# Host-side repacking of the input, modulation and output projection weights into per-partition contiguous slabs, with single-transfer loads and new landing counts

A Trainium2 kernel in raw Bass, reviewed for correctness before it was run.

## The reference

~~~python
import math
import jax, jax.numpy as jnp
from jax import lax
import numpy as np
D_MODEL = 1024
BATCH = 1
SEQ = 1024
DEPTH = 2
DEC_BATCH = 8
DEC_SEQ = 16
PAST_LEN = 512
CHUNK = 64
QBLOCK = 128
EPS = 1e-6
NEG = -1e30
CONV_W = 256
CONV_K = 3
MLA_HEADS = 4
Q_LORA = 256
KV_LORA = 128
QK_NOPE = 128
QK_ROPE = 64
V_HEAD = 128
MLA_W = MLA_HEADS * V_HEAD
MLA_THETA = 10000.0
MLA_SCALE = (QK_NOPE + QK_ROPE) ** -0.5
SWA_HEADS = 4
SWA_KV_HEADS = 2
SWA_G = SWA_HEADS // SWA_KV_HEADS
SWA_HD = 64
SWA_W = SWA_HEADS * SWA_HD
WINDOW = 128
SWA_CACHE = WINDOW - CHUNK
SWA_THETA = 150000.0
D_MIX = CONV_W + MLA_W + SWA_W
IN_SIZES = (CONV_W, CONV_W, CONV_W, CONV_W,
            Q_LORA, KV_LORA, QK_ROPE, MLA_W,
            SWA_HEADS * SWA_HD, SWA_KV_HEADS * SWA_HD, SWA_KV_HEADS * SWA_HD, SWA_W)
D_IN = sum(IN_SIZES)
kernel_name = "hybrid_stream_conv_mla_swasink_step"
def _split_points():
    pts, acc = [], 0
    for s in IN_SIZES[:-1]:
        acc += s
        pts.append(acc)
    return pts
def rmsnorm(x, g):
    x32 = x.astype(jnp.float32)
    y = x32 * lax.rsqrt(jnp.mean(x32 * x32, axis=-1, keepdims=True) + EPS)
    return (y * g.astype(jnp.float32)).astype(x.dtype)
def rope(x, pos, theta):
    half = x.shape[-1] // 2
    inv = theta ** (-jnp.arange(half, dtype=jnp.float32) / half)
    ang = pos.astype(jnp.float32)[:, None] * inv[None, :]
    shape = (ang.shape[0],) + (1,) * (x.ndim - 3) + (half,)
    cos = jnp.cos(ang).reshape(shape)
    sin = jnp.sin(ang).reshape(shape)
    x1 = x[..., :half].astype(jnp.float32)
    x2 = x[..., half:].astype(jnp.float32)
    return jnp.concatenate([x1 * cos - x2 * sin, x1 * sin + x2 * cos], axis=-1).astype(x.dtype)
def causal_conv3(u, buf, w):
    T = u.shape[1]
    ua = jnp.concatenate([buf.astype(u.dtype), u], axis=1)
    y = w[0] * ua[:, 0:T] + w[1] * ua[:, 1:T + 1] + w[2] * ua[:, 2:T + 2]
    return y, ua[:, -(CONV_K - 1):]
def mla_attention(q_nope, q_rope, k_nope, k_rope, v, mask):
    s = (jnp.einsum('bqhd,bkhd->bhqk', q_nope, k_nope)
         + jnp.einsum('bqhd,bkd->bhqk', q_rope, k_rope)).astype(jnp.float32) * MLA_SCALE
    if mask is not None:
        s = jnp.where(mask[None, None], s, NEG)
    p = jax.nn.softmax(s, axis=-1)
    return jnp.einsum('bhqk,bkhd->bqhd', p.astype(v.dtype), v)
def sink_attention(q, k, v, sink, mask):
    s = jnp.einsum('bnqhgd,bnkhd->bnhgqk', q, k).astype(jnp.float32) * (q.shape[-1] ** -0.5)
    if mask is not None:
        s = jnp.where(mask[None, :, None, None], s, NEG)
    sk = sink.astype(jnp.float32).reshape(SWA_KV_HEADS, SWA_G)[None, None, :, :, None, None]
    m = jnp.maximum(jnp.max(s, axis=-1, keepdims=True), sk)
    p = jnp.exp(s - m)
    p = p / (jnp.sum(p, axis=-1, keepdims=True) + jnp.exp(sk - m))
    return jnp.einsum('bnhgqk,bnkhd->bnqhgd', p.astype(v.dtype), v)
def hybrid_layer(x, c, pos, norm_g, w_mod, b_mod, w_in, conv_w, q_norm_g, kv_norm_g,
                 w_uq, w_ukv, swa_sink, w_out, past):
    B, T, _ = x.shape
    mod = jax.nn.silu(c) @ w_mod + b_mod
    shift, scale, gate = jnp.split(mod, 3, axis=-1)
    h = rmsnorm(x, norm_g) * (1.0 + scale[:, None]) + shift[:, None]
    z = h @ w_in
    (cv_h, cv_b, cv_c, cv_g, m_q, m_kv, m_kr, m_g, s_q, s_k, s_v, s_g) = jnp.split(z, _split_points(), axis=-1)
    buf = jnp.zeros((B, CONV_K - 1, CONV_W), x.dtype) if past is None else past[0]
    cy, conv_state = causal_conv3(cv_c * cv_h, buf, conv_w)
    out_conv = cv_b * cy * jax.nn.silu(cv_g)
    cq = rmsnorm(m_q, q_norm_g)
    qm = (cq @ w_uq).reshape(B, T, MLA_HEADS, QK_NOPE + QK_ROPE)
    q_nope = qm[..., :QK_NOPE]
    q_rope = rope(qm[..., QK_NOPE:], pos, MLA_THETA)
    ckv = rmsnorm(m_kv, kv_norm_g)
    krope = rope(m_kr, pos, MLA_THETA)
    if past is None:
        ckv_all, kr_all = ckv, krope
    else:
        ckv_all = jnp.concatenate([past[1].astype(ckv.dtype), ckv], axis=1)
        kr_all = jnp.concatenate([past[2].astype(krope.dtype), krope], axis=1)
    kv = (ckv_all @ w_ukv).reshape(B, ckv_all.shape[1], MLA_HEADS, QK_NOPE + V_HEAD)
    k_nope, v_mla = kv[..., :QK_NOPE], kv[..., QK_NOPE:]
    if past is None:
        nb = T // QBLOCK
        qn_b = jnp.moveaxis(q_nope.reshape(B, nb, QBLOCK, MLA_HEADS, QK_NOPE), 1, 0)
        qr_b = jnp.moveaxis(q_rope.reshape(B, nb, QBLOCK, MLA_HEADS, QK_ROPE), 1, 0)
        key_chunk = jnp.arange(T) // CHUNK
        def one_block(args):
            qn, qr, i = args
            q_chunk = (i * QBLOCK + jnp.arange(QBLOCK)) // CHUNK
            mask = key_chunk[None, :] <= q_chunk[:, None]
            return mla_attention(qn, qr, k_nope, kr_all, v_mla, mask)
        o = lax.map(one_block, (qn_b, qr_b, jnp.arange(nb)))
        o_mla = jnp.moveaxis(o, 0, 1).reshape(B, T, MLA_W)
    else:
        o_mla = mla_attention(q_nope, q_rope, k_nope, kr_all, v_mla, None).reshape(B, T, MLA_W)
    out_mla = o_mla * jax.nn.silu(m_g)
    q = rope(s_q.reshape(B, T, SWA_HEADS, SWA_HD), pos, SWA_THETA)
    k = rope(s_k.reshape(B, T, SWA_KV_HEADS, SWA_HD), pos, SWA_THETA)
    v = s_v.reshape(B, T, SWA_KV_HEADS, SWA_HD)
    if past is None:
        nc = T // CHUNK
        qb = q.reshape(B, nc, CHUNK, SWA_KV_HEADS, SWA_G, SWA_HD)
        kc = k.reshape(B, nc, CHUNK, SWA_KV_HEADS, SWA_HD)
        vc = v.reshape(B, nc, CHUNK, SWA_KV_HEADS, SWA_HD)
        pad = ((0, 0), (1, 0), (0, 0), (0, 0), (0, 0))
        k_band = jnp.concatenate([jnp.pad(kc, pad)[:, :nc], kc], axis=2)
        v_band = jnp.concatenate([jnp.pad(vc, pad)[:, :nc], vc], axis=2)
        valid = (jnp.arange(nc)[:, None] > 0) | (jnp.arange(2 * CHUNK)[None, :] >= CHUNK)
        o_swa = sink_attention(qb, k_band, v_band, swa_sink, valid[:, None, :]).reshape(B, T, SWA_W)
        swa_k_state, swa_v_state = k[:, T - SWA_CACHE:], v[:, T - SWA_CACHE:]
    else:
        k_all = jnp.concatenate([past[3].astype(k.dtype), k], axis=1)[:, None]
        v_all = jnp.concatenate([past[4].astype(v.dtype), v], axis=1)[:, None]
        qb = q.reshape(B, 1, T, SWA_KV_HEADS, SWA_G, SWA_HD)
        o_swa = sink_attention(qb, k_all, v_all, swa_sink, None).reshape(B, T, SWA_W)
        swa_k_state, swa_v_state = k, v
    out_swa = o_swa * jax.nn.silu(s_g)
    out = jnp.concatenate([out_conv, out_mla, out_swa], axis=-1) @ w_out
    x = x + gate[:, None] * out
    return x, (conv_state, ckv, krope, swa_k_state, swa_v_state)
def setup_inputs(seed: int = 0) -> dict:
    key = jax.random.key(seed)
    ks = jax.random.split(key, 21)
    def nrm(k, shape, scale):
        return jax.random.normal(k, shape, jnp.float32) * scale
    return {
        "x_prompt": nrm(ks[0], (BATCH, SEQ, D_MODEL), 1.0),
        "x_sample": nrm(ks[1], (DEC_BATCH, DEC_SEQ, D_MODEL), 1.0),
        "c_prompt": nrm(ks[2], (BATCH, D_MODEL), 1.0),
        "c_sample": nrm(ks[3], (DEC_BATCH, D_MODEL), 1.0),
        "cache_conv": nrm(ks[4], (DEPTH, DEC_BATCH, CONV_K - 1, CONV_W), 1.0),
        "cache_mla_ckv": nrm(ks[5], (DEPTH, DEC_BATCH, PAST_LEN, KV_LORA), 1.0),
        "cache_mla_krope": nrm(ks[6], (DEPTH, DEC_BATCH, PAST_LEN, QK_ROPE), 1.0),
        "cache_swa_k": nrm(ks[7], (DEPTH, DEC_BATCH, SWA_CACHE, SWA_KV_HEADS, SWA_HD), 1.0),
        "cache_swa_v": nrm(ks[8], (DEPTH, DEC_BATCH, SWA_CACHE, SWA_KV_HEADS, SWA_HD), 1.0),
        "norm_g": 1.0 + nrm(ks[9], (DEPTH, D_MODEL), 0.05),
        "w_mod": nrm(ks[10], (DEPTH, D_MODEL, 3 * D_MODEL), D_MODEL ** -0.5),
        "b_mod": nrm(ks[11], (DEPTH, 3 * D_MODEL), 0.01),
        "w_in": nrm(ks[12], (DEPTH, D_MODEL, D_IN), D_MODEL ** -0.5),
        "conv_w": nrm(ks[13], (DEPTH, CONV_K, CONV_W), CONV_K ** -0.5),
        "q_norm_g": 1.0 + nrm(ks[14], (DEPTH, Q_LORA), 0.05),
        "kv_norm_g": 1.0 + nrm(ks[15], (DEPTH, KV_LORA), 0.05),
        "w_uq": nrm(ks[16], (DEPTH, Q_LORA, MLA_HEADS * (QK_NOPE + QK_ROPE)), Q_LORA ** -0.5),
        "w_ukv": nrm(ks[17], (DEPTH, KV_LORA, MLA_HEADS * (QK_NOPE + V_HEAD)), KV_LORA ** -0.5),
        "swa_sink": nrm(ks[18], (DEPTH, SWA_HEADS), 1.0),
        "w_out": nrm(ks[19], (DEPTH, D_MIX, D_MODEL), D_MIX ** -0.5),
        "final_norm_g": 1.0 + nrm(ks[20], (D_MODEL,), 0.05),
    }
def reference(x_prompt, x_sample, c_prompt, c_sample, cache_conv, cache_mla_ckv, cache_mla_krope,
              cache_swa_k, cache_swa_v, norm_g, w_mod, b_mod, w_in, conv_w, q_norm_g, kv_norm_g,
              w_uq, w_ukv, swa_sink, w_out, final_norm_g):
    past_len = cache_mla_ckv.shape[2]
    pos_p = jnp.arange(x_prompt.shape[1], dtype=jnp.int32)
    pos_s = past_len + jnp.arange(x_sample.shape[1], dtype=jnp.int32)
    xp, xs = x_prompt, x_sample
    st_p, st_s = [], []
    for i in range(DEPTH):
        xp, sp = hybrid_layer(xp, c_prompt, pos_p, norm_g[i], w_mod[i], b_mod[i], w_in[i], conv_w[i],
                              q_norm_g[i], kv_norm_g[i], w_uq[i], w_ukv[i], swa_sink[i], w_out[i], None)
        past = (cache_conv[i], cache_mla_ckv[i], cache_mla_krope[i], cache_swa_k[i], cache_swa_v[i])
        xs, ss = hybrid_layer(xs, c_sample, pos_s, norm_g[i], w_mod[i], b_mod[i], w_in[i], conv_w[i],
                              q_norm_g[i], kv_norm_g[i], w_uq[i], w_ukv[i], swa_sink[i], w_out[i], past)
        st_p.append(sp)
        st_s.append(ss)
    y_prompt = rmsnorm(xp, final_norm_g)
    y_sample = rmsnorm(xs, final_norm_g)
    conv_p = jnp.stack([s[0] for s in st_p])
    conv_s = jnp.stack([s[0] for s in st_s])
    ckv_p = jnp.stack([s[1] for s in st_p])
    ckv_s = jnp.stack([s[1] for s in st_s])
    kr_p = jnp.stack([s[2] for s in st_p])
    kr_s = jnp.stack([s[2] for s in st_s])
    sk_p = jnp.stack([s[3] for s in st_p])
    sk_s = jnp.stack([s[3] for s in st_s])
    sv_p = jnp.stack([s[4] for s in st_p])
    sv_s = jnp.stack([s[4] for s in st_s])
    return (y_prompt, y_sample, conv_p, conv_s, ckv_p, ckv_s, kr_p, kr_s, sk_p, sk_s, sv_p, sv_s)
_drawn_inputs = setup_inputs
def setup_inputs(seed=0):
    import zlib
    import numpy as np
    out = dict(_drawn_inputs(seed))
    spreads = {}
    factors = {'cache_mla_krope': 3.418, 'q_norm_g': 8.0, 'swa_sink': 8.0}
    for name, (base, spread) in spreads.items():
        noise = np.random.default_rng([zlib.crc32(name.encode()), seed]).standard_normal(out[name].shape)
        drawn = base * np.exp(spread * noise) if base else spread * noise
        out[name] = __import__('jax').numpy.asarray(drawn.astype(out[name].dtype))
    for name, factor in factors.items():
        out[name] = (out[name] * factor).astype(out[name].dtype)
    return out
~~~

## The kernel before

This version passed the check below.

Parts that the change does not touch are left out, as marked.

~~~python
import numpy as np
import concourse.bass as bass
from concourse import mybir
F32 = mybir.dt.float32
F32R = mybir.dt.float32r
BF16 = mybir.dt.bfloat16
ACT = mybir.ActivationFunctionType
ALU = mybir.AluOpType
AX = mybir.AxisListType
P = 128
D = 1024
KD = D // P
DEPTH = 2
SEQ, NB, TS = 1024, 8, 16
NTOK = SEQ + NB * TS
TILES = NTOK // P
ST = TILES - 1
PAST = 512
BLK = 384
NBLK = NTOK // BLK
D_IN = 2752
EPS = 1e-6
NEG = -1e30
HEADS = 4
MLA_SCALE = (128 + 64) ** -0.5
SWA_SCALE = 64 ** -0.5
CH = 64
CONVW = 256
KV_KR, Q_LAT, SK_SV, S_Q, S_G, M_G0, M_G1, CV_H, CV_C, CV_B, CV_G = range(11)
PAIRS = [(1280, 192), (1024, 256), (2240, 256), (1984, 256), (2496, 256), (1472, 256), (1728, 256),
         (0, 256), (512, 256), (256, 256), (768, 256)]
NIN, NOUT = 2 * len(PAIRS), KD
ORDER_B = (6, 7, 2, 3, 4, 5, 0, 1)
NSUM = NIN + 2 * NOUT
NSPLIT = NIN + NOUT + 2
TILES_A = 6
COLS_A = TILES_A * P
ACT_CHUNKS = [c for c in range(NIN) if c // 2 in (KV_KR, Q_LAT, S_Q, S_G, M_G0, M_G1, CV_G) or c == 2 * SK_SV]
SPLIT_AFTER = S_G + 1
N_SHIFT_SCALE, N_GATE = 8, 4
def plan_loads(last):
    loads = [("in", i) for i in range(2, len(PAIRS))] + [("uq", 0), ("ukv", 0)]
    loads += [("gate", i) for i in range(N_GATE)]
    loads += [] if last else [("next", i) for i in range(N_SHIFT_SCALE)]
    slots = [n % 2 for n in range(len(loads))]
    outs = [("out", i) for i in range(NOUT // 2)]
    slots += [(len(loads) + n) % 2 for n in range(len(outs))]
    loads += outs + [("again", 0)]
    slots.append(slots[-2])
    if not last:
        loads += [("after", 0), ("after", 1)]
        slots += [0, 1]
    landed, plan = [0, 0], {}
    for x, slot in zip(loads, slots):
        landed[slot] += 16 * {"out": 3, "again": 3}.get(x[0], 2 if x in (("in", CV_H), ("next", 0)) else 1)
        plan[x] = (slot, landed[slot])
    plan[("in", 0)], plan[("in", 1)] = (0, 0), (1, 0)
    return loads, plan, landed
V_G, V_BMOD, V_QG, V_KVG, V_CONV, V_ROWS = 0, 8, 32, 34, 35, 41
V_SINK = V_ROWS + 2 * 2 * NB
V_ALL = V_SINK + 2 * HEADS
SLOTS = 8
SPLIT_FROM = 3
PAIRS_S = NB // 2
def plan_attention():
    groups, job, unit = [], 0, 0
    def add(kind, idx, jobs, keys):
        nonlocal job, unit
        units = len(keys)
        groups.append(dict(kind=kind, idx=idx, jobs=list(range(job, job + jobs)), keys=keys,
                           units=list(range(unit, unit + units))))
        job += jobs
# ... lines 73 to 78 left out
GROUPS, NJOBS, NUNITS = plan_attention()
GROUP_OF = {j: g for g in GROUPS for j in g["jobs"]}
UNIT_OF = {n: g for g in GROUPS for n in g["units"]}
COPIER = [n % 2 for n in range(NUNITS)]
COPIES = [COPIER[:n + 1].count(COPIER[n]) for n in range(NUNITS)]
LAST = len(GROUPS) - 1
MOD_AT = {(1, 1): 0, (2, 1): 1, (3, 1): 2, (3, 3): 3, (4, 1): 4, (4, 3): 5, (5, 1): 6, (5, 3): 7, (6, 1): 8,
          (6, 4): 9, (7, 1): 10, (7, 4): 11}
LOCAL_FROM = 2 * CV_H - 2
OWN_KEYS = CH + TS
def slot_of(j):
    g = GROUP_OF[j]
    i = g["jobs"].index(j)
    if g["kind"] == "mla_p":
        return ((2, 3, 6, 7), (4, 5, 0, 1))[g["idx"] % 2][i]
    return 2 + g["idx"] % 2
SLOT_FREE = {}
# ... lines 96 to 98 left out
def plan_steps():
    steps, done, row = [], {"exp": -1, "norm": -1, "turn": -1, "scores": -1}, None
    def put(what, i):
        steps.append((what, i))
        if what in done:
            done[what] = i
# ... lines 105 to 113 left out
    def scores():
        g = GROUP_OF[done["scores"] + 1]
        if g["kind"] == "mla_p" and g["idx"] >= SPLIT_FROM and g["jobs"][0] == done["scores"] + 1:
            put("stack_q", g["idx"])
        put("scores", done["scores"] + 1)
# ... lines 119 to 126 left out
    for gi, g in enumerate(GROUPS):
# ... lines 128 to 135 left out
        for q, n in enumerate(units):
            if q == 0:
# ... lines 138 to 141 left out
                put("copy", n)
                if gi and GROUPS[gi - 1]["kind"] == "mla_p":
                    put("up", gi - 1)
            else:
# ... lines 146 to 176 left out
STEPS = plan_steps()
N_STORES = 5
DVE_STEPS, ACT_STEPS = 196, 50
class Signal:
    def __init__(self, nc, name, per, first=0):
        self.sem, self.per, self.name, self.first = nc.alloc_semaphore(name), per, name, first
    def at(self, layer, k):
        return layer * self.per + k + self.first
class Lane:
    def __init__(self, eng, layer, own=None):
        self.eng, self.layer, self.own, self.count = eng, layer, own, {}
    def link(self, ins, sig=None):
        sig = sig or self.own
        ins.then_inc(sig.sem, 1)
        begun = sig.per - sig.first if self.layer == -1 else 0
        self.count[sig.name] = self.count.get(sig.name, begun) + 1
        self.eng.wait_ge(sig.sem, sig.at(self.layer, self.count[sig.name]))
def build(nc, io):
    H_AT, X_AT, G_AT, RAW_AT, SPL_AT, TAB_AT, ZT_AT, SM_AT = (
        0, 73728, 115200, 152064, 168448, 184832, 194048, 203424)
    base = -(-nc.sbuf_base // 32) * 32
    def at(name, off, shape, dt=F32):
        return nc.alloc_sbuf_tensor_at(name, shape, dt, offset=base + off)
    h_hi = at("h_hi", H_AT, [P, KD, NTOK], F32R)
    h_lo = at("h_lo", H_AT + 36864, [P, KD, NTOK], F32R)
    scaled = at("scaled", H_AT + 36864, [P, KD, NTOK])
    x = at("x", X_AT, [P, KD, NTOK])
    vectors = at("vectors", X_AT + 36864, [P, V_ALL])
    cq = at("cq", X_AT, [P, 2, NTOK])
    ckvT = at("ckvT", X_AT + 9216, [P, NTOK])
    ckv = at("ckv", X_AT + 13824, [P, TILES, P])
    krT = at("krT", X_AT + 18432, [P, NTOK])
    sqT = at("sqT", X_AT + 23040, [P, 2, NTOK])
    skT = at("skT", X_AT + 32256, [P, NTOK])
    sv = at("sv", X_AT + 36864, [P, TILES, P])
    ckv_c = [at(f"ckv_c{i}", a, [P, 2, 4, P]) for i, a in enumerate((X_AT, X_AT + 32256, H_AT + 24576, H_AT + 28672))]
    mix = at("mix", G_AT, [P, KD, NTOK])
    tok = at("tok", G_AT, [P, TILES, D])
    raw = at("raw", RAW_AT, [P, 2, KD, 256])
    w_hi = [at(f"w_hi{s}", SPL_AT + 8192 * s, [P, KD, P], F32R) for s in range(2)]
    w_lo = [at(f"w_lo{s}", SPL_AT + 8192 * s + 4096, [P, KD, P], F32R) for s in range(2)]
    for s in range(4):
        w_hi.append(at(f"w_hi{2 + s}", G_AT + 8192 * s, [P, KD, P], F32R))
        w_lo.append(at(f"w_lo{2 + s}", G_AT + 8192 * s + 4096, [P, KD, P], F32R))
    sq_a = [at(f"sq_a{i}", ZT_AT + 3072 * i, [P, COLS_A]) for i in range(3)]
    sq_b = [at(f"sq_b{i}", a, [P, BLK]) for i, a in enumerate((G_AT + 32768, G_AT + 34304, X_AT + 38400))]
    tmp_s = at("tmp_s", G_AT + 35840, [P, P])
    ytok = at("ytok", H_AT, [P, 2, KD, NTOK])
    w_uqr = at("w_uqr", RAW_AT + 8192, [P, 2, 2 * P])
    modrow0 = at("modrow0", H_AT + 34816, [P, 2, 256])
    modrow = at("modrow", H_AT + 72704, [P, 256])
    w_uv = at("w_uv", ZT_AT + 4608, [P, HEADS, P])
    w_qkT = at("w_qkT", RAW_AT, [P, HEADS, 3 * P])
    w_ukT, w_uqT = w_qkT[:, :, 0:P], w_qkT[:, :, P:3 * P]
    crow = at("crow", SPL_AT, [1 + NB, D])
# ... lines 232 to 238 left out
    UW = 2 + SEQ + NB * (TS + 2)
    u = at("u", ZT_AT, [P, 2, UW])
    mq = at("mq", SPL_AT, [P, 2, HEADS, P])
    probs_lo = at("probs_lo", H_AT, [P, 6, 1024])
    probs_hi = at("probs_hi", X_AT + 23040, [P, 2, 1024])
    qa = at("qa", H_AT + 24576, [P, HEADS, NTOK])
    qr = at("qr", H_AT + 43008, [P, 2, NTOK])
    pT = at("pT", H_AT + 52224, [P, 3, 512])
    oL = at("oL", H_AT + 58368, [P, 2, HEADS, P])
    ckvT_c = [at(f"ckvT_c{i}", a, [P, 2, 512])
              for i, a in enumerate((H_AT + 62464, H_AT + 66560, H_AT + 32768, H_AT + 36864))]
    krT_c = [at(f"krT_c{i}", a, [P, 512])
             for i, a in enumerate((X_AT + 4096, X_AT + 6144, H_AT + 43008, H_AT + 45056))]
    sk_s = at("sk_s", X_AT + 32256, [P, NB, OWN_KEYS])
    sq_s = at("sq_s", X_AT + 17408, [P, NB, 2 * TS])
# ... lines 254 to 258 left out
    def sm(name, shape, dt=F32):
        size = int(np.prod(shape[1:])) * (2 if dt == BF16 else 4)
        t = at(name, small[0], shape, dt)
        small[0] += -(-size // 32) * 32
# ... lines 263 to 288 left out
    assert base + small[0] <= nc.sbuf_usable_end, (base + small[0], nc.sbuf_usable_end)
    ckv_hi = at("ckv_hi", TAB_AT, [P, NTOK], F32R)
    ckv_lo = at("ckv_lo", TAB_AT + 4608, [P, NTOK], F32R)
    kr_hi = at("kr_hi", SPL_AT, [P, NTOK], F32R)
    kr_lo = at("kr_lo", SPL_AT + 4608, [P, NTOK], F32R)
    qa_hi = [at(f"qa_hi{i}", a, [P, HEADS, P], F32R) for i, a in enumerate((ZT_AT, X_AT + 36864))]
    qa_lo = [at(f"qa_lo{i}", a, [P, HEADS, P], F32R) for i, a in enumerate((ZT_AT + 6656, X_AT + 38912))]
    qst = [at(f"qst{i}", a, [P, 2, 2, P], F32R) for i, a in enumerate((SPL_AT + 9216, H_AT + 70656))]
    qr_lo = at("qr_lo", SPL_AT + 11264, [P, 2, P], F32R)
    masks_f = at("masks_f", ZT_AT, [8, masks.shape[1]])
    own8, block_mask, half_rows, band_mask = masks[:, 0:P], masks[:, P:2 * P], masks[:, 2 * P:3 * P], masks[:, 3 * P:]
    psum = nc.alloc_psum_tensor("psum", [P, 8, 512], F32)
    modw = [[at(f"modw{half}{i}", H_AT + 18432 * half + 36864 * i, [P, 4, 2, 512]) for i in range(2)] for half in range(2)]
    xT = nc.dram_tensor("xT_scratch", (P, KD, NTOK), F32).ap()
    def sg(name, per=0, first=0):
        return Signal(nc, name, per, first)
    plans = {last: plan_loads(last) for last in (False, True)}
    w_in = [sg(f"weights_landed{s}", plans[False][2][s], 16) for s in range(2)]
    vec_in = sg("vectors_landed", 16, 16)
    tab_in = sg("rope_table_landed", 16 * 3, 16)
    sws_in = sg("sample_local_keys_and_values_landed", 16 * (3 + NB))
    svh_in = sg("swa_values_half_a_tile_early_landed", 64)
    mlc_in = [sg(f"mla_cache_landed{b}", 16 * 3) for b in range(PAIRS_S)]
    x_in = [sg(f"residual_landed{s}", 16) for s in range(2)]
    x_out_a = sg("residual_blocks_0_1_stored", 16 * KD, 16)
# ... lines 314 to 322 left out
    scaled_x = sg("x_scaled", 2 * NBLK, 4)
    gate_mm = sg("gate_summed", N_GATE)
    row_c = sg("modulation_row_copied", N_GATE + N_SHIFT_SCALE)
    row_T = sg("modulation_row_turned", N_GATE + N_SHIFT_SCALE)
    gate_c = sg("gate_copied", N_GATE)
    next_mm = sg("next_modulation_summed", N_SHIFT_SCALE)
    next_c = sg("next_modulation_copied", N_SHIFT_SCALE)
    mod_v = sg("modulation_ready", 1, 1)
    h_smp = sg("h_sample_modulated", 2)
# ... lines 332 to 388 left out
    s_tok = [sg(f"tokens_landed{i}") for i in range(3)]
    s_modw = [[sg(f"first_modulation_landed{half}{i}") for i in range(2)] for half in range(2)]
    s_ssq = sg("token_squares_summed")
    s_row = sg("first_modulation_rows_summed")
# ... lines 393 to 411 left out
    def blk(n):
        return slice(n * BLK, (n + 1) * BLK)
    def spread(ap, n):
        return ap.unsqueeze(2).broadcast_to([ap.shape[0], ap.shape[1], n])
    def tile(t):
        return slice(t * P, (t + 1) * P)
    def y_bank(t, half):
        return (0, 1, 3, 4, 6, 7)[2 * (t - TILES_A) + half] if t >= TILES_A else (0, 1, 3, 4)[(2 * t + half) % 4]
    def y_half(t, half):
        return ytok[:, half, t, 0:512] if t < KD else ytok[:, half, 0, 512:1024]
    HALVES = (slice(0, 64), slice(64, 128))
    QUADS = [(0, 32), (32, 0), (64, 96), (96, 64)]
    def w_slot(c):
        return c % 2 if c < NIN else (0, 1, 2, 3, 4, 5, 0, 1, 2, 3)[c - NIN]
    def w_views(c, last, load=None):
        if c >= NIN:
            k = c - NIN
            s = plans[last][1][("out", k // 2) if k < NOUT else ("again", 0)]
            src = raw[:, s[0], :, (c % 2) * P:(c % 2 + 1) * P]
            return s, src, lambda w: w[:, :, :]
        pair = c // 2
        s = plans[last][1][load or ("in", pair)]
        r = raw[:, s[0], :, :]
        if pair == KV_KR and c % 2 == 1:
            src = r[:, :, 128:192].unsqueeze(2).broadcast_to([P, KD, 2, 64])
            return s, src, lambda w: w[:, :, :].rearrange("p k (a d) -> p k a d", a=2)
        if pair in (S_Q, S_G):
            g = c % 2
            src = r.rearrange("p k (a g d) -> p k g a d", a=2, g=2)[:, :, g]
            return s, src, lambda w: w[:, :, :].rearrange("p k (a d) -> p k a d", a=2)
        return s, r[:, :, (c % 2) * P:(c % 2 + 1) * P], lambda w: w[:, :, :]
    def job_width(j):
        g = GROUP_OF[j]
        return P * len(g["keys"]) if g["kind"] == "mla_p" else 640
    def s_view(j):
        return psum[:, 2 * (j % 2):2 * (j % 2) + 2, :].rearrange("p a b -> p (a b)")[:, 0:job_width(j)]
    def probs(j):
        s = slot_of(j)
        return probs_lo[:, s, :] if s < 6 else probs_hi[:, s - 6, :]
    def p_view(j):
        return probs(j)[:, 0:job_width(j)]
# ... lines 453 to 455 left out
    with nc.Block() as block:
        @block.sync
        def _(sp):
            sp.dma_start(ident[:], io["c_ident"]).then_inc(s_const.sem, 16)
            sp.dma_start(masks_f[:], io["c_masks"]).then_inc(s_const.sem, 16)
            sp.dma_start(crow[0:1, :], io["c_prompt"]).then_inc(s_c.sem, 16)
            sp.dma_start(crow[1:1 + NB, :], io["c_sample"]).then_inc(s_c.sem, 16)
            xp = io["x_prompt"].rearrange("b (t p) d -> p (b t) d", p=P)
            for i, (a, b) in enumerate(((0, 4), (4, 8))):
                sp.dma_start(tok[:, a:b, :], xp[:, a:b, :]).then_inc(s_tok[i].sem, 16)
            sp.dma_start(tok[:, ST, :], io["x_sample"].rearrange("b t d -> (b t) d")).then_inc(s_tok[2].sem, 16)
            def load_pair(layer, i, slot):
                c0, w = PAIRS[i]
                src = io["w_in"][layer].rearrange("(k p) n -> p k n", p=P)[:, :, c0:c0 + w]
                for ks in ((slice(4, 8), slice(0, 4)) if i == CV_H else (slice(0, KD),)):
                    sp.dma_start(raw[:, slot, ks, 0:w], src[:, ks]).then_inc(w_in[slot].sem, 16)
            def load_vectors(layer):
                sp.dma_start(vectors[:], io["vectors"][layer]).then_inc(vec_in.sem, 16)
            load_vectors(0)
            for half in range(2):
                src = io["w_mod"][0].rearrange("(k p) n -> p k n", p=P)
                for i in range(2):
                    for a in range(2):
                        at_ = D * a + 512 * half
                        sp.dma_start(modw[half][i][:, :, a, :], src[:, 4 * i:4 * i + 4, at_:at_ + 512])\
                            .then_inc(s_modw[half][i].sem, 16)
                load_pair(0, half, half)
            sp.dma_start(tab[:], io["c_rope"][0]).then_inc(tab_in.sem, 16)
            sp.wait_ge(s_xa.sem, TILES)
            sp.wait_ge(s_xv.sem, TILES)
            sp.dma_start(xT[:, :, 0:COLS_A], x[:, :, 0:COLS_A]).then_inc(x_out_a.sem, 16)
            sp.dma_start(xT[:, :, COLS_A:], x[:, :, COLS_A:]).then_inc(x_out_b.sem, 16)
            def layer(L, last):
                lane = Lane(sp, L)
                loads, plan, _ = plans[last]
                def free(x):
                    kind, i = x
                    if kind in ("in", "out", "again"):
                        sp.wait_ge(lo_w.sem, lo_w.at(lane.layer, 2 * i + {"in": 0, "out": NIN, "again": NIN + NOUT}[kind]))
                    elif kind == "uq":
                        sp.wait_ge(qr_mm.sem, qr_mm.at(lane.layer, 2 * NBLK))
                    elif kind == "ukv":
                        sp.wait_ge(mq_mm.sem, mq_mm.at(lane.layer, 2))
                    elif kind == "gate":
                        sp.wait_ge(gate_mm.sem, gate_mm.at(lane.layer, i + 1))
                    else:
                        sp.wait_ge(next_mm.sem, next_mm.at(lane.layer, i + 1))
                def load(x):
                    kind, i = x
                    slot = plan[x][0]
                    before = [y for y in [("in", 0), ("in", 1)] + loads[:loads.index(x)] if plan[y][0] == slot][-1]
                    free(before)
                    sem = w_in[slot].sem
                    if kind in ("gate", "next"):
                        lm, col = (L, 2 * D + 256 * i) if kind == "gate" else (L + 1, 256 * i)
                        src = io["w_mod"][lm].rearrange("(k p) n -> p k n", p=P)[:, :, col:col + 256]
                        for ks in ((slice(4, 8), slice(0, 4)) if col == 0 else (slice(0, KD),)):
                            sp.dma_start(raw[:, slot, ks], src[:, ks]).then_inc(sem, 16)
                    elif kind == "in":
                        load_pair(L, i, slot)
                    elif kind == "after":
                        load_pair(L + 1, i, slot)
                    elif kind == "ukv":
                        sp.dma_start(w_qkT[:], io["w_qkT"][L]).then_inc(sem, 16)
                    elif kind == "uq":
                        sp.dma_start(w_uqr[:], io["w_uqr"][L]).then_inc(sem, 16)
                    else:
                        cols = slice(256 * i, 256 * i + 256)
                        src = io["w_out"][L, 0:768].rearrange("(k p) n -> p k n", p=P)[:, :, cols]
                        for kv in range(2):
                            src2 = io["w_out"][L, 768 + 128 * kv:896 + 128 * kv].rearrange(
                                "(g p) n -> p g n", g=2)[:, :, cols]
                            sp.dma_start(raw[HALVES[kv], slot, 6:8, :], src2).then_inc(sem, 16)
                        sp.dma_start(raw[:, slot, 0:6, :], src).then_inc(sem, 16)
                def rope_table(which, used):
                    sp.wait_ge(roped.sem, roped.at(lane.layer, used))
                    sp.dma_start(tab[:], io["c_rope"][which]).then_inc(tab_in.sem, 16)
                def cache(b):
                    if b == 0:
                        sp.wait_ge(qa_mm.sem, qa_mm.at(lane.layer, HEADS * NBLK))
                    elif b == 1:
                        sp.wait_ge(outs.sem, outs.at(lane.layer, 16 * N_STORES))
                    else:
                        sp.wait_ge(q_lo.sem, q_lo.at(lane.layer, ST - SPLIT_FROM))
                    sp.dma_start(ckvT_c[b][:], io["cache_mla_ckvT"][L, b]).then_inc(mlc_in[b].sem, 16)
                    sp.dma_start(krT_c[b][:], io["cache_mla_kropeT"][L, b]).then_inc(mlc_in[b].sem, 16)
                    sp.dma_start(ckv_c[b][:], io["cache_mla_ckv"][L, b]).then_inc(mlc_in[b].sem, 16)
                for x_ in loads[:len(PAIRS) - 2]:
                    load(x_)
                    if x_ == ("in", S_Q):
                        rope_table(1, 1)
                    elif x_ == ("in", CV_H):
                        sp.wait_ge(svt_c.sem, svt_c.at(lane.layer, 3))
                        for i, w in enumerate((4, 3)):
# ... lines 550 to 572 left out
                sp.dma_start(w_uv[:], io["w_uv"][L]).then_inc(w_uv_in.sem, 16)
                when = {("gate", r) if r < N_GATE else ("next", r - N_GATE): gi + q / 16 for (gi, q), r in MOD_AT.items()}
                when.update({("uq", 0): -2, ("ukv", 0): -3})
                todo = [(at_, cache, b) for b, at_ in enumerate((-1, -0.9, ST - 2.7, ST - 2.7))]
                for x_ in [x for x in loads if x[0] in ("gate", "next") or x in (("out", 0), ("out", 1))]:
                    slot = plan[x_][0]
                    before = [y for y in loads[:loads.index(x_)] if plan[y][0] == slot][-1]
                    todo.append((when[before], load, x_))
                for _, do, what in sorted(todo, key=lambda e: e[0]):
                    do(what)
                load(("out", 2))
# ... lines 584 to 589 left out
                if last:
                    sp.dma_start(fing[:], io["final_norm_g"].unsqueeze(0).broadcast_to([P, D])).then_inc(s_fing.sem, 16)
                    load(("again", 0))
                    return
                load_vectors(L + 1)
                load(("again", 0))
                sp.dma_start(tab[:], io["c_rope"][0]).then_inc(tab_in.sem, 16)
                for k in range(KD):
# ... lines 598 to 609 left out
            for t in range(TILES):
                sp.wait_ge(s_yv.sem, 2 * t + 2)
                dst = (io["y_sample"].rearrange("b t d -> (b t) d") if t == ST
                       else io["y_prompt"][0, tile(t), :])
                src = ytok[:, :, t, 0:512] if t < KD else ytok[:, :, 0, 512:1024]
                sp.dma_start(dst.rearrange("p (a c) -> p a c", a=2), src).then_inc(s_out.sem, 16)
            sp.wait_ge(s_out.sem, 16 * TILES)
            sp.wait_ge(outs.sem, outs.at(DEPTH, 0))
# ... lines 618 to 662 left out
        def _(pe):
# ... lines 664 to 724 left out
            mm.then_inc(s_cT.sem, 1)
            pe.wait_ge(s_cT.sem, 2)
            before = Lane(pe, -1)
            pe.wait_ge(s_xa.sem, TILES)
            pe.wait_ge(s_xv.sem, TILES)
            strips = ident[:].rearrange("p (i c) -> p i c", c=32)[:, :, 0:1 + NB]
            for half in range(2):
                for k in range(KD):
                    if k % 4 == 0:
                        pe.wait_ge(s_modw[half][k // 4].sem, 32)
                    for i in range(4):
                        mm = pe.matmul(psum[32 * i:32 * i + 32, half, 0:256], cT[:, k, :],
                                       modw[half][k // 4][:, k % 4, i // 2, 256 * (i % 2):256 * (i % 2) + 256],
                                       start=(k == 0), stop=(k == KD - 1))
                mm.then_inc(s_row.sem, 1)
                if half == 0:
                    x_spread(before, 0)
                    x_spread(before, 1)
                pe.wait_ge(s_rowc.sem, half + 1)
                for j in range(2):
                    mm = pe.matmul(psum[:, 4 + half, 4 * (1 + NB) * j:4 * (1 + NB) * (j + 1)].rearrange("p (i c) -> p i c", i=4),
                                   modrow0[:, half, tile(j)], strips, start=True, stop=True)
                mm.then_inc(s_mod.sem, 1)
            pe.sem_inc(z_done.sem, 1)
            def layer(L, last):
                lane = Lane(pe, L)
                plan = plans[last][1]
                def modulation(kind, i, sig):
                    s, count = plan[(kind, i)]
                    pe.wait_ge(w_in[s].sem, w_in[s].at(lane.layer, count))
                    for k in range(KD):
                        strip = slice(32 * (k % 4), 32 * (k % 4) + 32)
                        mm = pe.matmul(psum[strip, 7, 0:256], cT[:, k, :], raw[:, s, k, :],
                                       start=(k < 4), stop=(k >= 4))
                    mm.then_inc(sig.sem, 1)
                def products(w, blocks, ks):
                    for n, bank in blocks:
                        for k in ks:
                            for i, (w_, h) in enumerate(((w_hi[w], h_hi), (w_lo[w], h_hi), (w_hi[w], h_lo))):
                                mm = pe.matmul(psum[:, bank, 0:BLK], w_[:, k, :], h[:, k, blk(n)],
# ... lines 765 to 770 left out
                HALF_K = (range(0, 4), range(4, 8))
# ... lines 772 to 853 left out
                def local_scores(t):
# ... lines 855 to 859 left out
                    if t == ST:
                        pe.wait_ge(sws_in.sem, sws_in.at(lane.layer, 16 * (3 + NB)))
                        pe.wait_ge(own_k.sem, own_k.at(lane.layer, 1))
                        for b in range(NB):
                            i, strip = b // 4, slice(32 * (b % 4), 32 * (b % 4) + 32)
                            for kv, half in enumerate(HALVES):
                                mm = pe.matmul(local_s[strip, kv, P * i:P * i + OWN_KEYS],
                                               sq_s[half, b, :], sk_s[half, b, :],
                                               start=True, stop=True)
                    for i in range(2 if t < ST else 0):
                        for a in range(2):
                            first = t * P - CH if t and a == 0 else t * P
                            w = P if t or a else CH
                            q = slice(t * P + CH * a, t * P + CH * a + CH)
                            for kv, half in enumerate(HALVES):
                                to = local_s[HALVES[a], kv, P * i:P * i + P]
                                mm = pe.matmul(to[:, 0:w], sqT[half, i, q], skT[half, first:first + w],
                                               start=True, stop=True)
# ... lines 878 to 917 left out
                def query_weights(k):
                    if k == 0:
                        s, count = plan[("ukv", 0)]
                        pe.wait_ge(w_in[s].sem, w_in[s].at(lane.layer, count))
                    pe.wait_ge(turn_c.sem, turn_c.at(lane.layer, 2 + k))
                    for h in range(HEADS):
# ... lines 924 to 946 left out
                s_uq, count = plan[("uq", 0)]
                pe.wait_ge(w_in[s_uq].sem, w_in[s_uq].at(lane.layer, count))
                def q_rope(m):
                    n, j = divmod(m, 2)
# ... lines 951 to 1121 left out
        def _(act):
# ... lines 1123 to 1154 left out
            for k in range(3):
                square_b(before, k, k)
            act.wait_ge(w_in[0].sem, w_in[0].at(0, 0))
            for c in range(2):
                _, src, view = w_views(c, False)
# ... lines 1160 to 1168 left out
            def layer(L, last):
                lane = Lane(act, L, act_step)
                def split_w(c, load=None):
                    (s, count), src, view = w_views(c, last, load)
                    act.wait_ge(w_in[s].sem, w_in[s].at(lane.layer, count))
                    lane.link(act.activation(view(w_hi[w_slot(c)]), src, ACT.Copy), hi_w)
                def rotate(src, pick, sig):
                    for i, (a, b) in enumerate(QUADS):
                        ins = act.activation(pick(rot[a:a + 32, :]), src[b:b + 32], ACT.Copy)
# ... lines 1178 to 1378 left out
        def _(dve):
# ... lines 1380 to 1383 left out
            for strip in range(2, 4):
                dve.wait_ge(s_pick.sem, strip - 1)
                dve.tensor_tensor(pick[:], pick[:], ident[:, 32 * strip:32 * strip + 1 + NB], ALU.add)\
                    .then_inc(s_pick.sem, 1)
# ... lines 1388 to 1430 left out
            def x_scale(lane, n, half):
# ... lines 1432 to 1439 left out
                if n == NBLK - 1:
# ... lines 1441 to 1446 left out
                    lane.link(dve.tensor_tensor(xs, xs, each(mod[:, 0, ks, 1:]), ALU.add), h_smp)
            def lo(lane, n, half, src, count):
                ks = slice(4 * half, 4 * half + 4)
                dve.wait_ge(hi_h.sem, hi_h.at(lane.layer, count))
# ... lines 1451 to 1487 left out
            def layer(L, last):
# ... lines 1489 to 1534 left out
                for c in range(NIN):
# ... lines 1536 to 1555 left out
                    elif pair in (KV_KR, SK_SV, S_Q):
                        dve.wait_ge(tab_in.sem, tab_in.at(lane.layer, 0 if pair == KV_KR else 16))
                        out = {KV_KR: krT[:], SK_SV: skT[:], S_Q: sqT[:, j, :]}[pair]
                        tt(b3(out), z, b3(tab[:, 0, :]), ALU.mult, sig=z_dve)
# ... lines 1560 to 1658 left out
                for what, i in STEPS:
# ... lines 1660 to 1687 left out
                    elif what == "mod" and (i < N_GATE or not last):
                        if i < N_GATE:
                            dve.wait_ge(gate_mm.sem, gate_mm.at(lane.layer, i + 1))
                        else:
                            dve.wait_ge(next_mm.sem, next_mm.at(lane.layer, i - N_GATE + 1))
                        cp(modrow[:], psum[:, 7, 0:256], sig=row_c)
                    elif what == "modT" and (i < N_GATE or not last):
                        turned_rows += 1
                        dve.wait_ge(row_T.sem, row_T.at(lane.layer, turned_rows))
                        sums = psum[:, 7, 0:2 * (1 + NB)].rearrange("p (k c) -> p k c", k=2)
                        if i < N_GATE:
                            m = i
                            tt(mod[:, 2, 2 * m:2 * m + 2], sums,
                               spread(vec[:, V_BMOD + 16 + 2 * m:V_BMOD + 18 + 2 * m], 1 + NB), ALU.add, sig=gate_c)
                        else:
                            m = i - N_GATE
                            cp(mod[:, m // 4, 2 * (m % 4):2 * (m % 4) + 2], sums, sig=next_c)
                for n in range(NBLK):
# ... lines 1706 to 1782 left out
_OUTS = [("y_prompt", (1, 1024, 1024)), ("y_sample", (8, 16, 1024)),
         ("conv_stateT", (2, 128, 2, 18)), ("mla_ckvT", (2, 128, 1152)), ("mla_kropeT", (2, 64, 1152)),
         ("swa_kT", (2, 128, 192)), ("swa_v", (2, 128, 2, 128))]
_INS = ["x_prompt", "x_sample", "c_prompt", "c_sample", "cache_conv", "cache_mla_ckv", "cache_mla_krope",
        "cache_swa_k", "cache_swa_v", "norm_g", "w_mod", "b_mod", "w_in", "conv_w", "q_norm_g", "kv_norm_g",
        "w_uq", "w_ukv", "swa_sink", "w_out", "final_norm_g"]
def constants():
    masks = np.zeros((NB, 3 * P + CH), np.float32)
    for b in range(NB):
        own = np.arange(P) // TS == b
        masks[b, 0:P] = own
        masks[b, P:2 * P] = np.where(own, 0, NEG)
    masks[0, 2 * P:2 * P + CH] = 1
    masks[1, 2 * P + CH:3 * P] = 1
    masks[0, 3 * P:] = NEG
    pos = np.concatenate([np.arange(1024), np.tile(512 + np.arange(16), 8)]).astype(np.float32)
    rope = np.zeros((2, 128, 2, 1152), np.float32)
    for i, theta in enumerate((10000.0, 150000.0)):
        inv = np.float32(theta) ** (-np.arange(32, dtype=np.float32) / np.float32(32))
        ang = (pos[None, :] * inv[:, None]).astype(np.float32)
        cos, sin = np.cos(ang), np.sin(ang)
        rope[i, :, 0] = np.tile(cos, (4, 1))
        rope[i, :, 1] = np.concatenate([-sin, sin, -sin, sin])
    return {"c_ident": np.eye(128, dtype=np.float32), "c_masks": masks,
            "c_rope": rope}
def kernel(**inputs):
# ... lines 1809 to 1811 left out
    arrays, io = {}, {}
    named = {n: np.ascontiguousarray(inputs[n]) for n in _INS}
    ckv, kr = (named.pop(n).reshape(DEPTH, PAIRS_S, 2, PAST, -1) for n in ("cache_mla_ckv", "cache_mla_krope"))
    named["cache_mla_ckvT"] = np.ascontiguousarray(ckv.transpose(0, 1, 4, 2, 3))
    named["cache_mla_ckv"] = np.ascontiguousarray(ckv.reshape(DEPTH, PAIRS_S, 2, 4, P, P).transpose(0, 1, 4, 2, 3, 5))
    named["cache_mla_kropeT"] = np.ascontiguousarray(kr.transpose(0, 1, 2, 4, 3).reshape(DEPTH, PAIRS_S, P, PAST))
    sk = named.pop("cache_swa_k").transpose(0, 3, 4, 1, 2).reshape(DEPTH, P, NB, CH)
    named["cache_swa_kT"] = np.pad(sk, ((0, 0), (0, 0), (0, 0), (0, TS)))
    named["cache_swa_v"] = np.ascontiguousarray(named["cache_swa_v"].reshape(DEPTH, 2, 4, CH, P).transpose(0, 1, 3, 2, 4))
    w_uq, w_ukv = named.pop("w_uq").reshape(DEPTH, 2, P, HEADS, 192), named.pop("w_ukv").reshape(DEPTH, P, HEADS, 256)
    named["w_uqr"] = np.ascontiguousarray(w_uq[..., P:].transpose(0, 2, 1, 3, 4).reshape(DEPTH, P, 2, 2 * P))
    named["w_uv"] = np.ascontiguousarray(w_ukv[..., P:])
    named["w_qkT"] = np.concatenate([w_ukv[..., :P].transpose(0, 3, 2, 1),
                                     w_uq[..., :P].transpose(0, 4, 3, 1, 2).reshape(DEPTH, P, HEADS, 2 * P)], axis=3)
    rows = [named.pop(n).reshape(DEPTH, -1, P) for n in ("norm_g", "b_mod", "q_norm_g", "kv_norm_g", "conv_w")]
    rows.append(named.pop("cache_conv").reshape(DEPTH, 2 * NB, 2, P).transpose(0, 2, 1, 3).reshape(DEPTH, 4 * NB, P))
    sink = named.pop("swa_sink")
    rows.append(np.broadcast_to(sink[:, :, None], (DEPTH, HEADS, P)))
    rows.append(np.tile(np.repeat(sink.reshape(DEPTH, 2, 1, 2), 2, axis=2).repeat(TS, axis=3), (1, 1, 1, 4))
                .reshape(DEPTH, HEADS, P))
    named["vectors"] = np.ascontiguousarray(np.concatenate(rows, axis=1).transpose(0, 2, 1))
    named.update(constants())
    for name, a in named.items():
        arrays[f"in_{name}"] = a
        io[name] = nc.dram_tensor(f"in_{name}", a.shape, mybir.dt.from_np(a.dtype), kind="ExternalInput").ap()
    for name, shape in _OUTS:
        io[name] = nc.dram_tensor(f"out_{name}", shape, F32, kind="ExternalOutput").ap()
# ... lines 1839 to 1843 left out
    return (got["y_prompt"], got["y_sample"],
            state[:, 0:2].reshape(DEPTH, 1, 2, CONVW), state[:, 2:].reshape(DEPTH, NB, 2, CONVW),
            ckv[:, None, 0:SEQ], ckv[:, SEQ:].reshape(*sample, P),
            kr[:, None, 0:SEQ], kr[:, SEQ:].reshape(*sample, 64),
            sk[:, 0:CH].reshape(DEPTH, 1, CH, 2, 64), sk[:, CH:].reshape(*sample, 2, 64),
            sv[:, CH:, 0].reshape(DEPTH, 1, CH, 2, 64), sv[:, :, 1].reshape(*sample, 2, 64))
~~~

## The change

The three large weight matrices are rearranged on the host so that each 256-column strip becomes one slab in which every partition's data for all eight K chunks is contiguous. Each load into a `raw` slot is then one DMA with runs of up to 8 KiB per partition, instead of up to three DMAs made of 1 KiB pieces. The head permutation of the sliding-window query and gate columns, and the half-partition arrangement of the last `w_out` rows, also move to the host. The landing plan then counts 16 per load, and the on-chip views read the packed layout through a flat alias of `raw`.

~~~diff
--- before.py
+++ after.py
@@ -51,9 +51,9 @@
         loads += [("after", 0), ("after", 1)]
         slots += [0, 1]
     landed, plan = [0, 0], {}
     for x, slot in zip(loads, slots):
-        landed[slot] += 16 * {"out": 3, "again": 3}.get(x[0], 2 if x in (("in", CV_H), ("next", 0)) else 1)
+        landed[slot] += 16
         plan[x] = (slot, landed[slot])
     plan[("in", 0)], plan[("in", 1)] = (0, 0), (1, 0)
     return loads, plan, landed
 V_G, V_BMOD, V_QG, V_KVG, V_CONV, V_ROWS = 0, 8, 32, 34, 35, 41
@@ -212,8 +212,9 @@
     ckv_c = [at(f"ckv_c{i}", a, [P, 2, 4, P]) for i, a in enumerate((X_AT, X_AT + 32256, H_AT + 24576, H_AT + 28672))]
     mix = at("mix", G_AT, [P, KD, NTOK])
     tok = at("tok", G_AT, [P, TILES, D])
     raw = at("raw", RAW_AT, [P, 2, KD, 256])
+    flat = at("raw_flat", RAW_AT, [P, 2, KD * 256])
     w_hi = [at(f"w_hi{s}", SPL_AT + 8192 * s, [P, KD, P], F32R) for s in range(2)]
     w_lo = [at(f"w_lo{s}", SPL_AT + 8192 * s + 4096, [P, KD, P], F32R) for s in range(2)]
     for s in range(4):
         w_hi.append(at(f"w_hi{2 + s}", G_AT + 8192 * s, [P, KD, P], F32R))
@@ -297,9 +298,9 @@
     qr_lo = at("qr_lo", SPL_AT + 11264, [P, 2, P], F32R)
     masks_f = at("masks_f", ZT_AT, [8, masks.shape[1]])
     own8, block_mask, half_rows, band_mask = masks[:, 0:P], masks[:, P:2 * P], masks[:, 2 * P:3 * P], masks[:, 3 * P:]
     psum = nc.alloc_psum_tensor("psum", [P, 8, 512], F32)
-    modw = [[at(f"modw{half}{i}", H_AT + 18432 * half + 36864 * i, [P, 4, 2, 512]) for i in range(2)] for half in range(2)]
+    modw = [[at(f"modw{half}{i}", H_AT + 18432 * half + 36864 * i, [P, 4, 4, 256]) for i in range(2)] for half in range(2)]
     xT = nc.dram_tensor("xT_scratch", (P, KD, NTOK), F32).ap()
     def sg(name, per=0, first=0):
         return Signal(nc, name, per, first)
     plans = {last: plan_loads(last) for last in (False, True)}
@@ -430,15 +431,12 @@
             src = raw[:, s[0], :, (c % 2) * P:(c % 2 + 1) * P]
             return s, src, lambda w: w[:, :, :]
         pair = c // 2
         s = plans[last][1][load or ("in", pair)]
-        r = raw[:, s[0], :, :]
+        w = PAIRS[pair][1]
+        r = flat[:, s[0], 0:KD * w].rearrange("p (k n) -> p k n", n=w)
         if pair == KV_KR and c % 2 == 1:
             src = r[:, :, 128:192].unsqueeze(2).broadcast_to([P, KD, 2, 64])
-            return s, src, lambda w: w[:, :, :].rearrange("p k (a d) -> p k a d", a=2)
-        if pair in (S_Q, S_G):
-            g = c % 2
-            src = r.rearrange("p k (a g d) -> p k g a d", a=2, g=2)[:, :, g]
             return s, src, lambda w: w[:, :, :].rearrange("p k (a d) -> p k a d", a=2)
         return s, r[:, :, (c % 2) * P:(c % 2 + 1) * P], lambda w: w[:, :, :]
     def job_width(j):
         g = GROUP_OF[j]
@@ -464,22 +462,19 @@
             for i, (a, b) in enumerate(((0, 4), (4, 8))):
                 sp.dma_start(tok[:, a:b, :], xp[:, a:b, :]).then_inc(s_tok[i].sem, 16)
             sp.dma_start(tok[:, ST, :], io["x_sample"].rearrange("b t d -> (b t) d")).then_inc(s_tok[2].sem, 16)
             def load_pair(layer, i, slot):
-                c0, w = PAIRS[i]
-                src = io["w_in"][layer].rearrange("(k p) n -> p k n", p=P)[:, :, c0:c0 + w]
-                for ks in ((slice(4, 8), slice(0, 4)) if i == CV_H else (slice(0, KD),)):
-                    sp.dma_start(raw[:, slot, ks, 0:w], src[:, ks]).then_inc(w_in[slot].sem, 16)
+                w = KD * PAIRS[i][1]
+                sp.dma_start(flat[:, slot, 0:w], io["w_in"][layer, i, :, 0:w]).then_inc(w_in[slot].sem, 16)
             def load_vectors(layer):
                 sp.dma_start(vectors[:], io["vectors"][layer]).then_inc(vec_in.sem, 16)
             load_vectors(0)
             for half in range(2):
-                src = io["w_mod"][0].rearrange("(k p) n -> p k n", p=P)
                 for i in range(2):
                     for a in range(2):
-                        at_ = D * a + 512 * half
-                        sp.dma_start(modw[half][i][:, :, a, :], src[:, 4 * i:4 * i + 4, at_:at_ + 512])\
-                            .then_inc(s_modw[half][i].sem, 16)
+                        src = io["w_mod"][0, 4 * a + 2 * half:4 * a + 2 * half + 2, :, 1024 * i:1024 * i + 1024]
+                        sp.dma_start(modw[half][i][:, 2 * a:2 * a + 2].rearrange("p b k n -> p b (k n)"),
+                                     src.rearrange("b p n -> p b n")).then_inc(s_modw[half][i].sem, 16)
                 load_pair(0, half, half)
             sp.dma_start(tab[:], io["c_rope"][0]).then_inc(tab_in.sem, 16)
             sp.wait_ge(s_xa.sem, TILES)
             sp.wait_ge(s_xv.sem, TILES)
@@ -506,12 +501,10 @@
                     before = [y for y in [("in", 0), ("in", 1)] + loads[:loads.index(x)] if plan[y][0] == slot][-1]
                     free(before)
                     sem = w_in[slot].sem
                     if kind in ("gate", "next"):
-                        lm, col = (L, 2 * D + 256 * i) if kind == "gate" else (L + 1, 256 * i)
-                        src = io["w_mod"][lm].rearrange("(k p) n -> p k n", p=P)[:, :, col:col + 256]
-                        for ks in ((slice(4, 8), slice(0, 4)) if col == 0 else (slice(0, KD),)):
-                            sp.dma_start(raw[:, slot, ks], src[:, ks]).then_inc(sem, 16)
+                        lm, strip = (L, N_SHIFT_SCALE + i) if kind == "gate" else (L + 1, i)
+                        sp.dma_start(flat[:, slot], io["w_mod"][lm, strip]).then_inc(sem, 16)
                     elif kind == "in":
                         load_pair(L, i, slot)
                     elif kind == "after":
                         load_pair(L + 1, i, slot)
@@ -519,15 +512,9 @@
                         sp.dma_start(w_qkT[:], io["w_qkT"][L]).then_inc(sem, 16)
                     elif kind == "uq":
                         sp.dma_start(w_uqr[:], io["w_uqr"][L]).then_inc(sem, 16)
                     else:
-                        cols = slice(256 * i, 256 * i + 256)
-                        src = io["w_out"][L, 0:768].rearrange("(k p) n -> p k n", p=P)[:, :, cols]
-                        for kv in range(2):
-                            src2 = io["w_out"][L, 768 + 128 * kv:896 + 128 * kv].rearrange(
-                                "(g p) n -> p g n", g=2)[:, :, cols]
-                            sp.dma_start(raw[HALVES[kv], slot, 6:8, :], src2).then_inc(sem, 16)
-                        sp.dma_start(raw[:, slot, 0:6, :], src).then_inc(sem, 16)
+                        sp.dma_start(flat[:, slot], io["w_out"][L, i]).then_inc(sem, 16)
                 def rope_table(which, used):
                     sp.wait_ge(roped.sem, roped.at(lane.layer, used))
                     sp.dma_start(tab[:], io["c_rope"][which]).then_inc(tab_in.sem, 16)
                 def cache(b):
@@ -733,9 +720,9 @@
                     if k % 4 == 0:
                         pe.wait_ge(s_modw[half][k // 4].sem, 32)
                     for i in range(4):
                         mm = pe.matmul(psum[32 * i:32 * i + 32, half, 0:256], cT[:, k, :],
-                                       modw[half][k // 4][:, k % 4, i // 2, 256 * (i % 2):256 * (i % 2) + 256],
+                                       modw[half][k // 4][:, i, k % 4, :],
                                        start=(k == 0), stop=(k == KD - 1))
                 mm.then_inc(s_row.sem, 1)
                 if half == 0:
                     x_spread(before, 0)
@@ -1822,8 +1809,23 @@
     named["w_uqr"] = np.ascontiguousarray(w_uq[..., P:].transpose(0, 2, 1, 3, 4).reshape(DEPTH, P, 2, 2 * P))
     named["w_uv"] = np.ascontiguousarray(w_ukv[..., P:])
     named["w_qkT"] = np.concatenate([w_ukv[..., :P].transpose(0, 3, 2, 1),
                                      w_uq[..., :P].transpose(0, 4, 3, 1, 2).reshape(DEPTH, P, HEADS, 2 * P)], axis=3)
+    def slabs(w, n):
+        w = w.reshape(DEPTH, KD, P, n, 256).transpose(0, 3, 2, 1, 4)
+        return np.ascontiguousarray(w.reshape(DEPTH, n, P, KD * 256))
+    named["w_mod"] = slabs(named["w_mod"], N_GATE + N_SHIFT_SCALE)
+    w_out = named["w_out"].reshape(DEPTH, KD, P, D)
+    local = w_out[:, 6:8].reshape(DEPTH, 2, 2, 64, D).transpose(0, 2, 1, 3, 4).reshape(DEPTH, 2, P, D)
+    named["w_out"] = slabs(np.concatenate([w_out[:, 0:6], local], axis=1), N_GATE)
+    w_in = named.pop("w_in")
+    pairs = []
+    for i, (c0, w) in enumerate(PAIRS):
+        cols = w_in[:, :, c0:c0 + w].reshape(DEPTH, KD, P, w)
+        if i in (S_Q, S_G):
+            cols = cols.reshape(DEPTH, KD, P, 2, 2, 64).swapaxes(3, 4).reshape(DEPTH, KD, P, w)
+        pairs.append(np.pad(cols.transpose(0, 2, 1, 3).reshape(DEPTH, P, KD * w), ((0, 0), (0, 0), (0, KD * (256 - w)))))
+    named["w_in"] = np.stack(pairs, axis=1)
     rows = [named.pop(n).reshape(DEPTH, -1, P) for n in ("norm_g", "b_mod", "q_norm_g", "kv_norm_g", "conv_w")]
     rows.append(named.pop("cache_conv").reshape(DEPTH, 2 * NB, 2, P).transpose(0, 2, 1, 3).reshape(DEPTH, 4 * NB, P))
     sink = named.pop("swa_sink")
     rows.append(np.broadcast_to(sink[:, :, None], (DEPTH, HEADS, P)))
~~~

## The check

The check is the build for the chip, then a run in the instruction-level simulator with its race detector on. The run must end, and the outputs must be finite and agree with the reference within bounds. The ways it can end:

A. it passes
B. a data race: two accesses to the same memory (SBUF, PSUM or DRAM) that nothing orders, a PSUM bank conflict among them
C. a semaphore race: a wait that different increments can meet, or an increment or clear that is not ordered with a wait and can change what the wait sees
D. deadlock or hang: instructions wait on each other for ever, whether the build finds the cycle, the simulator stops, or the run times out
E. NaN or inf turns up in an output or on the way
F. wrong values: finite, but they differ from the reference by more than the check allows
G. a read of memory that was never written or still holds another tile's data, or an access out of bounds
H. the build refuses the kernel: no space, an operand or instruction that the hardware rules do not allow, or a check of the builder such as low-precision accumulation
I. the chip stops the program with an error

## The review, before the run

**Landing counts.** `landed[slot] += 16` must match one DMA per load in every branch. `load_pair` now issues one DMA for every pair, CV_H included. "gate" and "next" issue one from `io["w_mod"][lm, strip]`. "ukv" and "uq" already issued one. "out" and "again" share the else branch, which is now one DMA, and "after" goes through `load_pair`. No branch still issues two or three.

The prologue loads pairs 0 and 1 once each, which is the `first` of 16. `plan[("in", 0)] = (0, 0)` therefore waits for 16 in layer 0. In layer 1 it waits for `per + 16`, where `per` is the layer-0 total of the slot, including "after". The visible consumers, `split_w` and `modulation` among them, wait for the full count from the plan. A partial-count wait in the omitted lines would break, but no visible code uses one.

**Slot reuse.** `load` still calls `free(before)` for the previous load in the same slot. It waits on `lo_w`, `qr_mm`, `mq_mm`, `gate_mm` or `next_mm`, so the earlier contents have been consumed. At most one load per slot is in flight, so increments of different loads cannot mix on `w_in[slot]`. The new `flat` has the same base and size as `raw`: 2 × 2048 fp32, 8192 bytes per slot. The write footprint stays inside the slot.

**w_in layout.** The host packs `(DEPTH, P, KD * w)` and pads it to 2048, and `load_pair` moves `0:KD*w`. For KV_KR, w is 192, so 1536 elements land. `w_views` splits them with `n=w`, so `r[:, :, 128:192]` is the rope part. Elements 1536 to 2047 are neither loaded nor read for that pair.

For S_Q and S_G the old view took `(a g d) -> g a d`. The host now does `reshape(..., 2, 2, 64).swapaxes(3, 4)`, which gives g, a, d. Chunk g is therefore columns 128g to 128g+127 in (a, d) order, as before. The destination view becomes plain three-dimensional with the same element order.

**w_mod layout.** `slabs` yields (layer, strip, p, k·256+n) with 12 strips. The gate strip `N_SHIFT_SCALE + i` is column 2048+256i, and the next strip `i` is column 256i. `modulation` reads `raw[:, s, k, :]`, which is flat offset 256k.

For the first layer, `4*a + 2*half + {0,1}` starts at column 1024a + 512·half + {0,256}. It lands in block `2*a + {0,1}`, which is the matmul's `i`. The range `1024*i:1024*i+1024` is k = 4i to 4i+3, read as `[:, i, k % 4, :]`. `modw` keeps 4096 fp32 per partition, so its 16384 bytes still fit the 18432-byte spacing. Two DMAs per `s_modw` semaphore still match the wait for 32.

**w_out layout.** The old code put row 768 + 128·kv + 64·g + p at partition 64·kv + p, k = 6+g. The new code reshapes rows 768 and up to (kv, g, 64, D) and transposes to (g, kv, 64, D), which gives the same placement. Slab i holds columns 256i to 256i+255. `w_views` for `c >= NIN` reads `raw` in 256-wide k blocks, which matches.

**Build rules.** All DMAs are fp32 to fp32 on the SP queue, with 128 partitions outermost and contiguous last dimensions. Existing loads such as `tab` (2304 contiguous elements) and `w_qkT` have the same form. The Trainium skill's DMA page forbids stepping partitions in a later SBUF dimension; no new destination does so. Merging `(k n)` in the `modw` destination is legal because k steps by 256.

**Numerics and PSUM.** The same values enter the same matmuls in the same order with the same banks and flags. All repacked arrays stay fp32, and the zero pad is never loaded.

**Least trusted place.** The omitted code deserves the least trust. A hidden reader of `io["w_in"]`, `io["w_mod"]` or `io["w_out"]` in the old shape, or a hidden user of the four-dimensional S_Q view, would fail. The visible low-part and split paths all go through `w_views`, and every visible load goes through `load` or `load_pair`, apart from the `modw` loads, which were updated.

Chances: A 92%, B 2%, C 1%, D 1%, E 0.5%, F 2%, G 0.5%, H 1%, I 0%.

Forecast: A

## The result

The version read memory that it had not written, or went out of bounds.

~~~text
RuntimeError: Attempt to read data for sbuf tensor raw_67 (id: 24) accessed memory that's potentially conflicting with
  - raw_flat_68 (line 199, 
~~~

## The repair

A later version passed the same check. Against the failing version:

~~~diff
--- before.py
+++ after.py
@@ -207,19 +207,19 @@
     ckv = at("ckv", X_AT + 13824, [P, TILES, P])
     krT = at("krT", X_AT + 18432, [P, NTOK])
     sqT = at("sqT", X_AT + 23040, [P, 2, NTOK])
     skT = at("skT", X_AT + 32256, [P, NTOK])
     sv = at("sv", X_AT + 36864, [P, TILES, P])
     ckv_c = [at(f"ckv_c{i}", a, [P, 2, 4, P]) for i, a in enumerate((X_AT, X_AT + 32256, H_AT + 24576, H_AT + 28672))]
     mix = at("mix", G_AT, [P, KD, NTOK])
     tok = at("tok", G_AT, [P, TILES, D])
     raw = at("raw", RAW_AT, [P, 2, KD, 256])
-    flat = at("raw_flat", RAW_AT, [P, 2, KD * 256])
+    flat = raw[:, :, :, :].rearrange("p s k n -> p s (k n)")
     w_hi = [at(f"w_hi{s}", SPL_AT + 8192 * s, [P, KD, P], F32R) for s in range(2)]
     w_lo = [at(f"w_lo{s}", SPL_AT + 8192 * s + 4096, [P, KD, P], F32R) for s in range(2)]
     for s in range(4):
         w_hi.append(at(f"w_hi{2 + s}", G_AT + 8192 * s, [P, KD, P], F32R))
         w_lo.append(at(f"w_lo{2 + s}", G_AT + 8192 * s + 4096, [P, KD, P], F32R))
     sq_a = [at(f"sq_a{i}", ZT_AT + 3072 * i, [P, COLS_A]) for i in range(3)]
     sq_b = [at(f"sq_b{i}", a, [P, BLK]) for i, a in enumerate((G_AT + 32768, G_AT + 34304, X_AT + 38400))]
     tmp_s = at("tmp_s", G_AT + 35840, [P, P])
     ytok = at("ytok", H_AT, [P, 2, KD, NTOK])
~~~

## Why

The fault is one line: `flat = at("raw_flat", RAW_AT, [P, 2, KD * 256])`. The helper `at` returns `nc.alloc_sbuf_tensor_at(...)`, so this line makes a second SBUF tensor. It starts at `RAW_AT` and covers the same bytes as `raw = at("raw", RAW_AT, [P, 2, KD, 256])`. Per partition that is 2 × 2048 fp32, or 16384 bytes, under two tensor identities.

The change moved every visible write made through `raw` to the new name. `load_pair` writes `flat[:, slot, 0:w]`. The "gate" and "next" loads write `flat[:, slot]` from `io["w_mod"][lm, strip]`. The "out" and "again" loads write `flat[:, slot]` from `io["w_out"][L, i]`. No visible line still writes through `raw`.

The reads moved only in part. `w_views` for the input projection now reads `flat[:, s[0], 0:KD * w]`, which agrees with the writer. Two visible readers kept the old name:

- `modulation` uses `raw[:, s, k, :]` as a matmul operand.
- `w_views` for `c >= NIN` returns `raw[:, s[0], :, (c % 2) * P:(c % 2 + 1) * P]`.

These reads reach bytes whose last writer was `raw_flat`. The simulator refuses such a read by a matmul, an activation or a `tensor_tensor`, and the message names both tensors: a read of "sbuf tensor raw_67" against "raw_flat_68 (line 199, ". Counting up from the repair's hunk, which starts at line 207 with `ckv`, line 199 is the `return nc.alloc_sbuf_tensor_at` inside `at`. The printed location therefore fits the allocation rather than the offending read.

Sharing bytes is not refused by itself. `w_qkT` at `RAW_AT` and `w_uqr` at `RAW_AT + 8192` already overlapped `raw` in the version that passed. Their loads write `w_qkT[:]` and `w_uqr[:]` under those same names, and the visible views `w_ukT` and `w_uqT` are slices of `w_qkT`. In the printed lines of that version `raw` too was written and read as `raw`. The new alias was the first visible one written under one name and read under another.

The message is cut off and does not name the instruction. In the visible load order, `("gate", 0)` comes before every "next" and "out" load. The first "out" load in a slot also waits for an earlier modulation load there to be consumed. The layer-0 gate matmul is thus the likeliest first reader, but omitted lines could hold an earlier one.

The repair replaces the allocation with `flat = raw[:, :, :, :].rearrange("p s k n -> p s (k n)")`. `flat` becomes an access pattern of `raw` itself. The merge is valid because k steps by exactly 256 elements, the length of n. Every write through `flat` is now a write of `raw`, so both remaining `raw` readers find bytes written under their own tensor.

The repair changes neither addresses, nor DMA shapes, nor semaphores. It gives the checker the correct owner of bytes that the loads had already placed where the readers look, so it cures what the checker objected to and changes no data movement.

It is the only changed line, and the repaired version passed. That clears the host packing, the one-DMA landing counts, the `modw` reshape and the `w_views` edits of any part in the failure. Pointing the two `raw` readers at `flat` would be an alternative (not run).

## On a chip

Probably only the checker objects. The Trainium skill's "SBUF — State Buffer" page says an engine operand is a start address with step and count pairs, so a tensor's name does not reach the hardware, and by the code both names give the same bytes behind the same semaphore waits. No chip run is shown.

## The review in hindsight

The step that fell short, though its arithmetic is right, is: "The new `flat` has the same base and size as `raw`: 2 × 2048 fp32, 8192 bytes per slot. The write footprint stays inside the slot." It compared addresses and stopped there. It assumed that two allocations over the same bytes are interchangeable for the simulator.

The review then looked at both visible readers of `raw`. It said "`modulation` reads `raw[:, s, k, :]`, which is flat offset 256k", and that `w_views` for `c >= NIN` "reads `raw` in 256-wide k blocks, which matches". Each sentence pairs a writer called `flat` with a reader called `raw` and checks only the offset.

The code showed the problem before any run. `at` calls `alloc_sbuf_tensor_at`, so `flat` is a separate tensor and not a view. After the change a search for writes to `raw[` in the printed code finds none, while two reads of it remain. The overlapping `w_qkT` and `w_uqr` point to the pattern the kernel had kept to: load under the name that is later read.

The review put its least trust in omitted lines, and gave G 0.5%, although every line needed was visible. Its layout and count checks were sound, as the one-line repair confirms.

## What to carry to other kernels

When a change adds a second allocation over an existing buffer, list every write and every read by tensor name as well as by address. A read through one name of bytes last written through another was refused here even though offset, size and ordering all matched. Where only a different shape is wanted, derive it from the existing tensor with a rearrange, as the repair did. After moving writers to a new name, search for readers left on the old one.
